# A change to a kernel

A Trainium2 kernel in Tile. Each change is traced through the code before it is run; then its result is given, and at the end why.

## The inputs

From the reference program:

~~~python
D_MODEL = 1024
BATCH = 1
SEQ = 512
DEPTH = 1
DEC_BATCH = 1
DEC_SEQ = 1024
PAST_LEN = 128
D_FF = 2816
MIX_WIDTH = D_MODEL
RG_WIDTH = D_MODEL // 4
RG_HEADS = 4
RG_BW = RG_WIDTH // RG_HEADS
RG_C = 8.0
CONV_W = 4
CONV_LEFT = 2
ATT_HEADS = 4
HEAD_DIM = D_MODEL // 16
ATT_WIDTH = ATT_HEADS * 2 * HEAD_DIM
F_WIDTH = MIX_WIDTH - RG_WIDTH - ATT_WIDTH
F_GROUPS = 4
F_GW = F_WIDTH // F_GROUPS
Q_BLOCK = 128
SPLITS = [RG_WIDTH, 2 * RG_WIDTH, 2 * RG_WIDTH + ATT_WIDTH, 2 * RG_WIDTH + 2 * ATT_WIDTH, 2 * RG_WIDTH + 3 * ATT_WIDTH]
V_OFF = 2 * RG_WIDTH + 2 * ATT_WIDTH
IN_WIDTH = 2 * RG_WIDTH + 3 * ATT_WIDTH + F_WIDTH
ALPHA = (2.0 * DEPTH) ** 0.25
BETA = (8.0 * DEPTH) ** -0.25
LN_EPS = 1e-5
NORM_EPS = 1e-5
kernel_name = 'hymba_rglru_diffattn_fnet_macaron_encoder'
~~~

The reference program's inputs, by name, type and shape:

~~~text
x_prompt: float32 [1, 512, 1024]
x_sample: float32 [1, 1024, 1024]
ln_g: float32 [1, 3, 1024]
ln_b: float32 [1, 3, 1024]
ffn1_wg: float32 [1, 1024, 2816]
ffn1_wu: float32 [1, 1024, 2816]
ffn1_wd: float32 [1, 2816, 1024]
ffn2_wg: float32 [1, 1024, 2816]
ffn2_wu: float32 [1, 1024, 2816]
ffn2_wd: float32 [1, 2816, 1024]
w_in: float32 [1, 1024, 2304]
conv_w: float32 [1, 4, 256]
conv_b: float32 [1, 256]
rg_wa: float32 [1, 2, 4, 64, 64]
rg_ba: float32 [1, 2, 256]
rg_wx: float32 [1, 2, 4, 64, 64]
rg_bx: float32 [1, 2, 256]
rg_lambda: float32 [1, 2, 256]
lambda_qk: float32 [1, 4, 64]
subln_g: float32 [1, 128]
w_out: float32 [1, 1024, 1024]
~~~

## The kernel

This version passes the check below. Parts that the changes do not touch are left out, as marked.

~~~python
import math
from contextlib import ExitStack, contextmanager
from itertools import chain, cycle, islice
import numpy as np
import concourse.bacc as bacc
import concourse.bass as bass
import concourse.tile as tile
from concourse import mybir
from concourse.bass_utils import run_bass_kernel_spmd
from concourse.masks import make_identity
dt = mybir.dt
F32, F32R, F16, BF16 = dt.float32, dt.float32r, dt.float16, dt.bfloat16
AF = mybir.ActivationFunctionType
ALU = mybir.AluOpType
PSUM = bass.MemoryType.PSUM
DRAM = bass.MemoryType.DRAM
P = 128
D = 1024
KD = D // P
FF = 2816
CH = 512
SEQS = (512, 1024)
RG, HEADS, HD = 256, 4, 64
ATT = HEADS * 2 * HD
FW, FGW = 256, 64
ALPHA = 2.0 ** 0.25
EPS = 1e-5
LAM_INIT = 0.8 - 0.6 * math.exp(0.0)
OFF_Q, OFF_K, OFF_V, OFF_F = 2 * RG, 2 * RG + ATT, 2 * RG + 2 * ATT, 2 * RG + 3 * ATT
PASSES = ((0, 0), (0, 1), (1, 0))
DIST0 = 896
NCH, TPC = 3, CH // P
QC = 256
EARLY, LATE = 3, 2
RPACE = lambda n: 2 * n
FIRST = 30
PACE = lambda n: 2 + 2.4 * n + max(0, n - 14) * (0.8 - 2.4)
AHEAD = {(q, h): 2 + ((q, h) == (9, 2)) for q in range(2) for h in range(HEADS)}
RATE = (8, 1)
STORE = lambda nc, t: nc.sync
FN = 256
BATCH = 4
POOLED = lambda t: t % 2 == 0
MIXER = lambda nc, q, qb: nc.vector
LOOK = (2, 3)
CHUNKS = ((0, 0), (1, 0), (1, CH))
SLOTS = {"xt": 6, "w": 5, "x": 6, "p": 2, "a": 5, "b": 2, "d": 2}
TURNS, TURNS_LATE = "axaxapaxaxapx", "apaxaapax"
MIXER_SLOTS = {"r": 2, "m": 4}
FFN_SLOTS = {"t": 6, "h": 5}
MIXER_BANKS = {"big": 3, "mm": 2}
FFN_BANKS = {"up": 4, "big": 2}
ROWS = sum(SEQS) // P
HALF = ROWS // 2
HT = HALF // 2 * P
UNITS = 5
PAIR = 2 * P
NP = FF // PAIR
SEVEN = range(7)
STAGE = 2
PREP = 3
SCRATCH = 2048
SQ_SCALE = 2.0 ** 64
def f32(ap):
    return ap.bitcast(F32)
def run(steps):
    for _ in steps:
        pass
class Steps:
    def __init__(self, *parts):
        self.parts, self.done = chain(*parts), 0
    def __iter__(self):
        return self
    def __next__(self):
        self.done += 1
        return next(self.parts)
def along(steps, others, share):
    for n, _ in enumerate(steps):
        while others.done < int(share(n)):
            next(others, None)
    run(others)
class Kernel:
    def __init__(self, tc, ins, outs):
        self.tc, self.nc, self.ins, self.outs = tc, tc.nc, ins, outs
    def slot(self, tag, shape, dtype=F32):
        if tag == "any":
            tag = next(self.turns)
        elif tag == "any_b":
            tag = next(self.turns_b)
        pool, bufs = (self.shared, SLOTS) if tag in SLOTS else (self.pool, self.slots)
        return pool.tile([P] + shape, dtype, tag=tag, name=tag, bufs=bufs[tag])
    def psum(self, tag, shape):
        return self.ps.tile([P] + shape, F32, tag=tag, name=tag, bufs=self.banks[tag])
    @contextmanager
    def phase(self, name, slots, banks):
        with self.tc.tile_pool(name=name, bufs=1, reuse_waits="tile") as self.pool, \
                self.tc.tile_pool(name=f"{name}_ps", bufs=1, space=PSUM, reuse_waits="tile") as self.ps:
            self.slots, self.banks, self.raw = slots, banks, "r" if "r" in slots else "a"
            yield
    def tiny(self, tag, shape):
        return self.small.tile([P] + shape, F32, tag=tag, name=tag)
    def split(self, hi, lo, src):
        self.nc.scalar.copy(hi, src)
        self.nc.vector.tensor_sub(lo, src, f32(hi))
    def mm3(self, out, lhs, rhs, first, last, onto=False):
        for n, (l, r) in enumerate(PASSES):
            self.nc.tensor.matmul(out, lhs(l), rhs(r), start=first and n == 0, stop=last and n == 2, skip_group_check=onto)
    def weights(self, src):
        _, a, b = src.shape
        raw = self.slot(self.raw, [a, b])
        self.nc.sync.dma_start(raw, src)
        w = self.slot("w", [2, a, b], F32R)
        self.split(w[:, 0], w[:, 1], raw)
        return w
    def transposed(self, xt, col, x):
        ps = self.psum("big", [KD, P])
        for k in range(KD):
            self.nc.tensor.transpose(ps[:, k, :], x[:, k * P:(k + 1) * P], self.ident)
        self.split(xt[0][:, :, col:col + P], xt[1][:, :, col:col + P], ps)
    def load_rows(self, src, tag):
        xs = []
        for row in src:
            x = self.slot(tag, [D])
            self.nc.sync.dma_start(x, row)
            xs.append(x)
        return xs
    def columns(self, rows):
        made = []
        def get():
            if not made:
                made.append([self.slot("xt", [KD, CH], F32R) for _ in range(2)])
                for t, x in enumerate(rows()):
                    self.transposed(made[0], t * P, x)
            return made[0]
        return get
    def columns_to(self, rows, to):
        for t, row in enumerate(rows):
            x, = self.load_rows([row], "p")
            yield
            xt = [self.slot("a", [KD, P], F32R) for _ in range(2)]
            self.transposed(xt, 0, x)
            for l in range(2):
                self.nc.sync.dma_start(f32(to[l])[:, :, t * P:(t + 1) * P], f32(xt[l]))
            yield
    def columns_from(self, src):
        made = []
        def get():
            if not made:
                made.append([self.slot("xt", [KD, CH], F32R) for _ in range(2)])
                for x, l in zip(made[0], src):
                    self.nc.sync.dma_start(f32(x), f32(l))
            return made[0]
        return get
    def ln_params(self, i, tag):
        ps = [self.slot(tag, [D]) for _ in range(2)]
        for p, n in zip(ps, ("ln_g", "ln_b")):
            self.nc.sync.dma_start(p, self.ins[n][0][i:i + 1, :].to_broadcast([P, D]))
        return ps
    def layer_norm(self, rows, sums, params, dst=None, part=range(TPC)):
        nc = self.nc
        for t0 in part[::BATCH]:
            ts = range(t0, min(t0 + BATCH, part.stop))
            n = len(ts)
            st = self.tiny("st", [3, TPC])[:, :, :n]
            mean, var, rs = (st[:, i] for i in range(3))
            if sums.shape[2] > 1:
                nc.vector.tensor_reduce(mean, sums[:, t0:t0 + n], axis=mybir.AxisListType.X, op=ALU.add)
                nc.vector.tensor_scalar(mean, mean, -1.0 / D, None, op0=ALU.mult)
            else:
                nc.vector.tensor_scalar(mean, sums[:, t0:t0 + n, 0], -1.0 / D, None, op0=ALU.mult)
            for t in ts:
                k = t - t0
                nc.scalar.activation(self.slot("b", [D], BF16), rows[t], AF.Square, bias=mean[:, k:k + 1],
                                     accum_out=var[:, k:k + 1])
            nc.vector.tensor_scalar(var, var, 1.0 / D, EPS / ALPHA ** 2, op0=ALU.mult, op1=ALU.add)
            nc.gpsimd.tensor_tensor(rs, var, self.mhalf[:, :n], op=ALU.pow)
            for t in ts:
                a, k = rows[t], t - t0
                nc.vector.scalar_tensor_tensor(a, a, mean[:, k:k + 1], params[0], op0=ALU.add, op1=ALU.mult)
            for t in ts:
                a, k = rows[t], t - t0
                if POOLED(t):
                    nc.scalar.activation(a, a, AF.Identity, scale=rs[:, k:k + 1])
                    nc.gpsimd.tensor_add(a, a, params[1])
                else:
                    nc.vector.scalar_tensor_tensor(a, a, rs[:, k:k + 1], params[1], op0=ALU.mult, op1=ALU.add)
                if dst is not None:
                    STORE(nc, t).dma_start(dst[t], a)
    def seven(self, rows, store, order, add):
        nc = self.nc
        h = KD // 2
        for n, r in order:
            x, y = rows(r)
            xa, xb, ya, yb = x[:, :CH], x[:, CH:], y[:, :CH], y[:, CH:]
            if n == 2:
                add.tensor_tensor(xa, ya, xa, op=ALU.subtract)
            elif n == 3:
                add.tensor_tensor(xa, yb, xa, op=ALU.subtract)
            elif n == 5:
                add.tensor_tensor(ya, yb, ya, op=ALU.subtract)
            elif n == 6:
                add.tensor_tensor(xb, xb, xa, op=ALU.subtract)
            v = (xb, xa, xa, xa, yb, ya, xb)[n]
            ps = self.psum("big", [KD, P])[:, :h]
            for k in range(h):
                nc.tensor.transpose(ps[:, k, :], v[:, k * P:(k + 1) * P], self.ident)
            store(n, r, ps)
            yield
    def operands(self):
        xt = [self.slot("xt", [UNITS, 2, HT], F32R) for _ in range(6)]
        h = KD // 2
        def pieces(n):
            done = 0
            while done < h:
                u = n * h + done
                m = min(h - done, UNITS - u % UNITS)
                yield done, done + m, xt[u // UNITS][:, u % UNITS:u % UNITS + m]
                done += m
        def store(n, r, ps):
            for k0, k1, to in pieces(n):
                to = to[:, :, :, r * P:(r + 1) * P]
                self.split(to[:, :, 0], to[:, :, 1], ps[:, k0:k1])
        def operand(n, k):
            u = n * h + k
            return xt[u // UNITS][:, u % UNITS]
        return pieces, store, operand
    def operands_to(self, rows, scr, order):
        def store(n, r, ps):
            e = self.slot("a", [KD // 2, 2, P], F32R)
            self.split(e[:, :, 0], e[:, :, 1], ps)
            self.nc.sync.dma_start(f32(scr[n])[:, :, :, r * P:(r + 1) * P], f32(e))
        return self.seven(rows, store, order, self.nc.vector)
    def operands_from(self, scr):
        pieces, _, operand = self.operands()
        for n in SEVEN:
            for k0, k1, to in pieces(n):
                self.nc.sync.dma_start(f32(to), f32(scr[n])[:, k0:k1])
        return operand
    def pairs(self, src):
        held = {}
        def get(r):
            if r not in held:
                held.clear()
                held[r] = self.load_rows([src[r], src[r + HALF // 2]], "p")
            return held[r]
        return get
    def ffn(self, n, which, src, dst, scr, first=False, beside=iter(()), staged=iter(()), meanwhile=iter(())):
        nc = self.nc
        h = KD // 2
        wg, wu, wd = (self.ins[f"ffn{n}_{w}"][0] for w in ("wg", "wu", "wd"))
        sums = self.consts.tile([P, 2, HALF, 1], F32, name=f"sums{n}")
        def load(p):
            ws = []
            for w in (wg, wu):
                raw = self.slot("w", [KD, PAIR])
                nc.sync.dma_start(raw, w[:, p * PAIR:(p + 1) * PAIR].rearrange("(k p) f -> p k f", p=P))
                ws.append(raw)
            return ws
        def load_down(p):
            out = []
            for i in range(2):
                f0 = p * PAIR + i * P
                w = self.slot("w", [2, D], F32R)
                for c0 in range(0, D, CH):
                    raw = self.slot("d", [CH])
                    nc.sync.dma_start(raw, wd[f0:f0 + P, c0:c0 + CH])
                    self.split(w[:, 0, c0:c0 + CH], w[:, 1, c0:c0 + CH], raw)
                out.append(w)
            return out
        class Weights:
            def __init__(s, raw, room=None):
                s.room = room or (lambda: self.slot("b", [h, P]))
                s.a11, s.a21 = raw[:, :h, :P], raw[:, :h, P:]
                s.a12, s.a22 = raw[:, h:, :P], raw[:, h:, P:]
            def made(s, k):
                if k == 0:
                    x = s.a12
                elif k == 1:
                    x = s.a11
                elif k == 2:
                    x = s.s1 = s.room()
                    nc.vector.tensor_add(x, s.a21, s.a22)
                elif k == 3:
                    x = s.s2 = s.room()
                    nc.vector.tensor_sub(x, s.s1, s.a11)
                elif k == 4:
                    x = s.s1
                    nc.vector.tensor_sub(x, s.a12, s.s2)
                elif k == 5:
                    x = s.s2
                    nc.vector.tensor_sub(x, s.a11, s.a21)
                else:
                    x = s.a22
                w = self.slot("a", [2, h, P], F32R)
                self.split(w[:, 0], w[:, 1], x)
                return w
        def quarter():
            return self.slot("t", [HT])
        def product(ps, w, k, onto=False):
            for c in range(h):
                x = operand(k, c)
                self.mm3(ps, lambda l: w[:, l, c, :], lambda r: x[:, r], not onto and c == 0, c == h - 1, onto)
        def up(m, w, got, between):
            b = self.psum("up", [CH])[:, :HT]
            product(b, w(), 0)
            yield
            a = self.psum("up", [CH])[:, :HT]
            product(a, w(), 1)
            s = quarter()
            nc.scalar.copy(s, a)
            nc.vector.tensor_add(s, s, b)
            out(m, got, 0, 0, s)
            yield
            c = self.psum("up", [CH])[:, :HT]
            product(c, w(), 2)
            p5 = quarter()
            nc.scalar.copy(p5, c)
            between()
            yield
            product(a, w(), 3, True)
            s = quarter()
            nc.scalar.copy(s, a)
            yield
            product(c, w(), 4, True)
            nc.vector.tensor_add(s, s, c)
            out(m, got, 0, 1, s)
            between()
            yield
            product(a, w(), 5, True)
            nc.scalar.copy(s2 := quarter(), a)
            nc.vector.tensor_add(s2, s2, p5)
            out(m, got, 1, 1, s2)
            between()
            yield
            product(a, w(), 6, True)
            out(m, got, 1, 0, a)
            yield
        def out(m, got, i, j, x):
            if m == 0:
                g = x if (i, j) != (1, 0) else quarter()
                nc.scalar.activation(g, x, AF.Silu)
                got[i, j] = g
            else:
                g = got[i, j]
                nc.vector.tensor_mul(g, g, x)
                ht = self.slot("h", [2, HT], F32R)
                self.split(ht[:, 0], ht[:, 1], g)
                got[i, j] = ht
        def down(got, ws, t, last):
            j, sl = t // 3, slice(t % 3 * P, (t % 3 + 1) * P)
            pd = self.psum("big", [D])
            for dh in range(2):
                cols = slice(dh * CH, (dh + 1) * CH)
                for i in range(2):
                    self.mm3(pd[:, cols], lambda l: got[i, j][:, l, sl], lambda r: ws[i][:, r, cols], i == 0, i == 1)
            acc = {"accum_out": sums[:, half, t, :]} if last else {}
            nc.vector.scalar_tensor_tensor(accs[t], pd, 0.5 / ALPHA, accs[t], op0=ALU.mult, op1=ALU.add, **acc)
        def norm(half, accs, parts):
            params = self.ln_params(which, "p")
            for part in parts:
                self.layer_norm(accs, sums[:, half], params, dst[half * HALF:(half + 1) * HALF], part)
                yield
        def prepared(todo):
            made = []
            def get():
                while todo and len(made) <= PREP:
                    w, k = todo.pop(0)
                    made.append(w.made(k))
                return made.pop(0)
            return get
        ready = iter(())
        if first:
            rows = self.load_rows(src[:HALF], "x")
            raws = load(0)
            _, store, operand = self.operands()
            ready = self.seven(lambda r: rows[r::3], store, [(k, r) for k in SEVEN for r in range(3)], nc.gpsimd)
            run(islice(ready, 6))
        else:
            raws = load(0)
            operand = self.operands_from(scr[0])
        staging = self.operands_to(self.pairs(src[HALF:]), scr[1], [(k, r) for r in range(3) for k in SEVEN])
        norms = accs = None
        for half in range(2):
            tiles = []
            for p in range(NP):
                got = {}
                rooms = [[], []]
                if not p:
                    both = [self.slot("p", [2, h, P]) for _ in raws]
                    rooms = [[iter((b[:, 0], b[:, 1])).__next__] for b in both]
                left = [Weights(r, *room) for r, room in zip(raws, rooms)]
                def between():
                    if tiles:
                        tiles.pop(0)()
                    elif norms:
                        next(norms, None)
                    if STAGE <= p:
                        next(staging, None)
                if p:
                    w = prepared([(x, k) for x in left for k in SEVEN])
                    products = chain(*(up(m, w, got, between) for m in range(2)))
                else:
                    w = prepared([(x, k) for k in SEVEN for x in left])
                    products = chain.from_iterable(zip(up(0, w, got, between), up(1, w, got, between)))
                for i, _ in enumerate(products):
                    if not p and i % 2:
                        run(islice(ready, 3))
                    if i == len(SEVEN) - 1:
                        if p + 1 < NP:
                            raws = load(p + 1)
                        ws = load_down(p)
                while tiles:
                    tiles.pop(0)()
                if p == 0:
                    if norms:
                        run(norms)
                    accs = self.load_rows(src[half * HALF:(half + 1) * HALF], "x")
                next(beside, None)
                order = range(HALF) if p < NP - 1 else (3, 0, 1, 2, 4, 5)
                tiles = [lambda got=got, ws=ws, t=t, last=p == NP - 1: down(got, ws, t, last) for t in order]
            run(staging)
            if half == 0:
                raws = load(0)
                operand = self.operands_from(scr[1])
                for tile in tiles:
                    tile()
                norms = norm(0, accs, [range(0, 3), range(3, 6)])
                staging = staged
            else:
                run(beside)
                norms = norm(1, accs, [range(t, t + 1) for t in order])
                for tile in tiles:
                    next(meanwhile, None)
                    tile()
                    next(norms)
                run(meanwhile)
    def project(self, xts):
        nc = self.nc
        w_in = self.ins["w_in"][0]
        def block(off, out):
            made = []
            def prepare():
                made.append(self.weights(w_in[:, off:off + P].rearrange("(k p) f -> p k f", p=P)))
            def chunk(c):
                xt, w = xts[c](), made[0]
                ps = self.psum("big", [CH])
                for k in range(KD):
                    self.mm3(ps, lambda l: w[:, l, k, :], lambda r: xt[r][:, k, :], k == 0, k == KD - 1)
                q, c0 = CHUNKS[c]
                out(q, slice(c0, c0 + CH), ps)
            return prepare, chunk
        def plain(name, j):
            def out(q, sl, ps):
                e = self.slot("any_b", [CH])
                nc.scalar.copy(e, ps)
                nc.sync.dma_start(self.scr[name, q][j, :, sl], e)
            return out
        def queries_or_keys(h, j):
            sc = HD ** -0.5 * 2.0 ** (2 * (h + 1))
            def out(q, sl, ps):
                e = [self.slot("any_b", [CH], F32R) for _ in range(2)]
                if j == 0:
                    nc.scalar.mul(e[0], ps, sc)
                    nc.vector.scalar_tensor_tensor(e[1], ps, sc, f32(e[0]), op0=ALU.mult, op1=ALU.subtract)
                else:
                    self.split(e[0], e[1], ps)
                for l in range(2):
                    nc.sync.dma_start(f32(self.scr["qk", q, h, j])[l, :, sl], f32(e[l]))
                self.projected.append((h, j, q, sl))
            return out
        def values(j):
            off, made = OFF_V + j * 2 * P, []
            def prepare():
                made.extend(self.weights(w_in[i * CH:(i + 1) * CH, off:off + 2 * P].rearrange("(k p) f -> p k f", p=P))
                            for i in range(2))
            def chunk(c):
                xt = xts[c]()
                q, c0 = CHUNKS[c]
                for t in range(TPC):
                    ps = self.psum("big", [2 * P])
                    for k in range(KD):
                        self.mm3(ps, lambda l: xt[l][:, k, t * P:(t + 1) * P], lambda r: made[k // 4][:, r, k % 4, :],
                                 k == 0, k == KD - 1)
                    e = self.slot("any_b", [2 * P])
                    nc.scalar.copy(e, ps)
                    nc.sync.dma_start(self.scr["v", q][c0 // P + t, :, j * 2 * P:(j + 1) * 2 * P], e)
# ... lines 487 to 491 left out
        for prepare, _ in blocks[:EARLY]:
# ... lines 493 to 501 left out
        for prepare, chunk in blocks[EARLY:-LATE]:
# ... lines 503 to 506 left out
        for prepare, _ in blocks[-LATE:]:
# ... lines 508 to 512 left out
    def rglru_consts(self):
        nc, ins, c = self.nc, self.ins, self.consts
        self.cw = c.tile([P, 4, 2], F32, name="cw")
        self.cb = c.tile([P, 2], F32, name="cb")
        self.ba = c.tile([P, 2, 2, 2], F32, name="ba")
        v = c.tile([P, 6, 4], F32, name="softplus")
        lam = v[:, 5].rearrange("p (a b) -> p a b", a=2)
        for cb in range(2):
            s = slice(cb * P, (cb + 1) * P)
            nc.sync.dma_start(self.cw[:, :, cb], ins["conv_w"][0][:, s].rearrange("j p -> p j"))
            nc.sync.dma_start(self.cb[:, cb:cb + 1], ins["conv_b"][0][s, None])
            for g, n in enumerate(("rg_ba", "rg_bx")):
                nc.sync.dma_start(self.ba[:, :, g, cb], ins[n][0][:, s].rearrange("d p -> p d"))
            nc.sync.dma_start(lam[:, :, cb], ins["rg_lambda"][0][:, s].rearrange("d p -> p d"))
        l4, z, e, s2, poly = v[:, 5], v[:, 0], v[:, 1], v[:, 2], v[:, 3]
        nc.vector.tensor_scalar(z, l4, -1.0, None, op0=ALU.mult)
        nc.vector.tensor_tensor(e, z, l4, op=ALU.min)
        nc.scalar.activation(e, e, AF.Exp)
        nc.vector.tensor_scalar_add(s2, e, 2.0)
        nc.vector.reciprocal(s2, s2)
        nc.vector.tensor_mul(e, e, s2)
        nc.vector.tensor_mul(s2, e, e)
        nc.vector.memset(poly, 1.0 / 17)
        for k in range(15, 0, -2):
            nc.vector.tensor_mul(poly, poly, s2)
            nc.vector.tensor_scalar_add(poly, poly, 1.0 / k)
        nc.vector.tensor_mul(poly, poly, e)
        nc.vector.tensor_scalar(z, z, 0.0, None, op0=ALU.max)
        nc.vector.scalar_tensor_tensor(z, poly, 2.0, z, op0=ALU.mult, op1=ALU.add)
        self.cl = c.tile([P, 2, 2, 2], F32, name="cl")
        for j in range(2):
            nc.vector.tensor_scalar(self.cl[:, j].rearrange("p a b -> p (a b)"), z, (-8.0, 8.0)[j], None, op0=ALU.mult)
# ... lines 545 to 547 left out
        raw = self.slot("r", [2, 2, 2, P])
# ... lines 549 to 611 left out
    def attention_consts(self):
# ... lines 613 to 617 left out
        self.lam = c.tile([P, 4], F32, name="lam")
# ... lines 619 to 625 left out
    def distances(self):
        nc = self.nc
        t, d = (self.slot("m", [DIST0 + SEQS[1]], F16) for _ in range(2))
        nc.gpsimd.iota(t, pattern=[[-1, DIST0 + SEQS[1]]], base=DIST0, channel_multiplier=1, allow_small_or_imprecise_dtypes=True)
        nc.vector.scalar_tensor_tensor(d, t, -1.0, t, op0=ALU.mult, op1=ALU.min)
        return d
    def attention(self, blocks, dist, others):
        nc = self.nc
        JQ = QC // P
        def ready(q, h):
            if q == 1 and h > 0:
                return (1, KD - 1, 0) in self.mixed
            return len(self.projected) >= (2 * NCH * (h + 1) if q == 0 and h < HEADS - 1 else 2 * NCH * (HEADS - 1) + 2)
        def load(q, h):
            while not ready(q, h):
                next(others)
            S = SEQS[q]
            if S > CH:
                qv, kd = self.slot("xt", [4, S], F32R), self.slot("xt", [2, 2, S], F32R)
                qs, vv = qv[:, 0:2], f32(qv[:, 2]).rearrange("p (b e) -> p b e", e=P)
            else:
                qs, kd, vv = self.slot("any", [2, S], F32R), self.slot("w", [2, 2, S], F32R), self.slot("any", [S // P, P])
            packs[q, h] = qs, kd, vv
            for i in range(2):
                s = slice(i * HD, (i + 1) * HD)
                nc.sync.dma_start(f32(qs[s]), f32(self.scr["qk", q, h, 0])[i].rearrange("(c p) s -> p c s", p=HD))
                yield
                for hl in range(2):
                    nc.sync.dma_start(f32(kd[s, hl]), f32(self.scr["qk", q, h, 1])[hl].rearrange("(c p) s -> p c s", p=HD))
                    yield
            nc.sync.dma_start(vv, self.scr["v", q][:, :, h * P:(h + 1) * P].rearrange("t p e -> p t e"))
        packs, chunks, pairs = {}, {}, []
        def scores(q, h, qb):
            S = SEQS[q]
# ... lines 660 to 706 left out
        def values(q, h, qc):
            NB = SEQS[q] // P
# ... lines 709 to 738 left out
        ahead, tails = [], []
# ... lines 740 to 757 left out
    def fnet(self, q, S):
        nc = self.nc
        H, N = S // 2, FN
# ... lines 761 to 777 left out
        ahead = folded(0)
# ... lines 779 to 796 left out
        parts = fourier_parts(S)
        order = [t for tiles, _, _ in parts for t in tiles]
        tabs = []
        def table():
            if order:
                tabs.append(self.slot("r", [2, 2, N], F32R))
                nc.sync.dma_start(f32(tabs[-1]), f32(self.scr["dft", q])[order.pop(0)])
        table()
        for tiles, sl, mirror in parts:
# ... lines 806 to 829 left out
        for cb in range(2):
            for l in range(2):
                nc.sync.dma_start(f32(self.scr["y", q, 6 + cb])[l], f32(ys[cb][l]))
            for c0 in range(0, S, CH):
                self.mixed[q, 6 + cb, c0] = 1
    def out_proj(self, c, src, accs, beside=None):
        nc = self.nc
        w_out = self.ins["w_out"][0]
        q, c0 = CHUNKS[c]
# ... lines 839 to 855 left out
        for dq in range(4):
# ... lines 857 to 872 left out
    def run(self):
        tc, nc, ins = self.tc, self.nc, self.ins
        with ExitStack() as ctx:
            self.consts = c = ctx.enter_context(tc.tile_pool(name="consts", bufs=1))
            self.small = ctx.enter_context(tc.tile_pool(name="small", bufs=4))
            dram = ctx.enter_context(tc.tile_pool(name="dram", bufs=1, space=DRAM))
            self.shared = ctx.enter_context(tc.tile_pool(name="shared", bufs=1))
            self.ident = c.tile([P, P], F32, name="ident")
            make_identity(nc, self.ident)
            self.turns_b = cycle("bd")
            self.mhalf = c.tile([P, 4], F32, name="mhalf")
            nc.vector.memset(self.mhalf, -0.5)
            self.ones = c.tile([P, 1], F32, name="ones")
            nc.vector.memset(self.ones, 1.0)
            self.sums = c.tile([P, NCH, TPC, 4], F32, name="sums")
            self.scr, self.projected, self.mixed = {}, [], {}
            for q, S in enumerate(SEQS):
                for n in ("rx", "rg", "f"):
                    self.scr[n, q] = dram.tile([2, P, S], F32, name=f"{n}_{q}")
                for h in range(HEADS):
                    for j in range(2):
                        self.scr["qk", q, h, j] = dram.tile([2, P, S], F32R, name=f"qk{q}{h}{j}")
                self.scr["v", q] = dram.tile([S // P, P, ATT], F32, name=f"v_{q}")
                for e in range(KD):
                    self.scr["y", q, e] = dram.tile([2, P, S], F32R, name=f"y{q}{e}")
                self.scr["dft", q] = dram.tile(list(ins[f"dft{q}"].shape), F32R, name=f"dft_{q}")
                self.scr["chan", q] = dram.tile(list(ins["chan"].shape[1:]), F32R, name=f"chan_{q}")
            x1 = [dram.tile([P, D], F32, name=f"x1_{i}") for i in range(ROWS)]
            x2 = [dram.tile([P, D], F32, name=f"x2_{i}") for i in range(ROWS)]
            x1p = [dram.tile([P, D], F32, name=f"x1p_{i}") for i in range(TPC)]
            xs = [x[0][t * P:(t + 1) * P, :] for x, S in zip((ins["x_prompt"], ins["x_sample"]), SEQS) for t in range(S // P)]
            outs = [o[0][t * P:(t + 1) * P, :] for o, S in zip(self.outs, SEQS) for t in range(S // P)]
            chunk = lambda rows, c: rows[c * TPC:(c + 1) * TPC]
            def tables():
                yield
                pieces = [(self.scr["chan", q].rearrange("a p n -> p a n"), ins["chan"][q].rearrange("a p n -> p a n"))
                          for q in range(2)]
                pieces += [(self.scr["dft", q][t, :, cs], ins[f"dft{q}"][t, :, cs])
                           for q in range(2) for t in range(ins[f"dft{q}"].shape[0]) for cs in range(2)]
                for n, (to, table) in enumerate(pieces):
                    b = self.slot("b", [2, FN], F32R)
                    nc.gpsimd.dma_start(b, table)
                    nc.sync.dma_start(f32(to), f32(b))
                    if n % 2:
                        yield
            scr = [[[dram.tile([P, KD // 2, 2, HT], F32R, name=f"ops{n}{i}{k}") for k in SEVEN] for i in range(2)] for n in range(2)]
            cols = [dram.tile([P, KD, CH], F32R, name=f"cols{l}") for l in range(2)]
            xts = [self.columns_from(cols)] + [self.columns(lambda c=c: self.load_rows(chunk(x1, c), "x")) for c in range(1, NCH)]
            project = self.project(xts)
            def begun():
                xts[0]()
                yield
                for _ in islice(project, EARLY):
                    yield
            with self.phase("ffn1", FFN_SLOTS, FFN_BANKS):
                self.ffn(1, 0, xs, x1, scr[0], True, tables(), self.columns_to(chunk(x1, 0), cols), begun())
            with self.phase("mixer", MIXER_SLOTS, MIXER_BANKS):
                self.mixer(project, x1, x2, x1p, chunk, scr[1][0])
            with self.phase("ffn2", FFN_SLOTS, FFN_BANKS):
                self.ffn(2, 2, x2, outs, scr[1])
    def mixer(self, project, x1, x2, x1p, chunk, scr):
        self.turns = cycle(TURNS)
        self.rglru_consts()
        self.attention_consts()
        gw = self.rglru_gates()
        recurrent = Steps(*(self.rglru(q, S, gw) for q, S in enumerate(SEQS)))
        run(islice(project, 10))
        dist = self.distances()
        along(islice(project, FIRST - 10), recurrent, RPACE)
        blocks = [[(q, h, b) for h in range(HEADS) for b in range(S // P)] for q, S in enumerate(SEQS)]
        accs = [[] for _ in range(NCH)]
        def norm(c, rows):
            params = self.ln_params(1, "x")
            self.layer_norm(rows, self.sums[:, c], params, chunk(x2, c))
        def first_norm():
            norm(0, self.load_rows(x1p, "x"))
            yield
        order = [(k, r) for r in range(3) for k in SEVEN]
        staging = self.operands_to(self.pairs(x2[:HALF]), scr, order)
        others = Steps(project, self.fnet(0, SEQS[0]), self.fnet(1, SEQS[1]),
                       self.out_proj(0, chunk(x1, 0), None, beside=x1p), first_norm(),
                       self.out_proj(1, chunk(x1, 1), accs[1]))
        along(self.attention(blocks[0] + blocks[1], dist, others), others, PACE)
        norm(1, accs[1])
        run(islice(staging, len(SEVEN)))
        for _ in self.out_proj(2, chunk(x1, 2), accs[2]):
            next(staging, None)
        run(staging)
        norm(2, accs[2])
def _r12(x):
    b = np.asarray(x, np.float32).view(np.uint32).astype(np.uint64)
    b = (b + 0x7FF + ((b >> 12) & 1)) & 0xFFFFF000
    return b.astype(np.uint32).view(np.float32)
def _hi_lo(x):
    hi = _r12(x.astype(np.float32))
    return np.stack([hi, _r12(x - hi)])
def fourier_parts(S):
    if S == 2 * FN:
        return [((0, 1), slice(0, S, 2), None), ((2, 3), slice(1, S, 2), None)]
    assert S == 4 * FN
    return [((0, 1), slice(0, S, 4), None), ((2, 3), slice(2, S, 4), None),
            ((4, 5, 6, 7), slice(1, S // 2, 2), slice(S - 1, S // 2, -2))]
# ... lines 975 to 979 left out
        for tiles, sl, _ in fourier_parts(S):
# ... lines 981 to 993 left out
def kernel(**inputs):
    nc = bacc.Bacc("TRN2", target_bir_lowering=False, num_devices=1, dynamic_dma_scratch_size=SCRATCH)
    arrays, ins = {}, {}
    for name, a in {**inputs, **_tables()}.items():
        a = np.ascontiguousarray(a)
        arrays[f"in_{name}"] = a
        ins[name] = nc.dram_tensor(f"in_{name}", a.shape, dt.from_np(a.dtype), kind="ExternalInput").ap()
    outs = [nc.dram_tensor(f"out_{i}", (1, S, D), F32, kind="ExternalOutput").ap() for i, S in enumerate(SEQS)]
    with tile.TileContext(nc) as tc:
        Kernel(tc, ins, outs).run()
    r = run_bass_kernel_spmd(nc, [arrays], core_ids=[0])
    return tuple(r.results[0][f"out_{i}"] for i in range(2))
~~~

## The check

Each version is built for the chip and then run in the instruction-level simulator with its race detector on. The run must end, and the outputs must be finite and agree with the reference within bounds. A version can fail by a data race, a semaphore race, a deadlock, NaN or inf, wrong values, a read of memory that it has not written, or a refusal by the build. The simulator fills memory that was never written with NaN and refuses most reads of bytes that still belong to an earlier tile. Tile gives a tile its slot at its first write; tiles of one tag take their slots in the order in which the code first writes them, while other ready work may be reordered; a deadlock over slots is found when the kernel is built.

## Change 1, to the kernel above

~~~diff
--- before.py
+++ after.py
@@ -48,8 +48,10 @@
 TURNS, TURNS_LATE = "axaxapaxaxapx", "apaxaapax"
 MIXER_SLOTS = {"r": 2, "m": 4}
 FFN_SLOTS = {"t": 6, "h": 5}
+LATE_SLOTS = {"t": 10, "h": 3}
 MIXER_BANKS = {"big": 3, "mm": 2}
 FFN_BANKS = {"up": 4, "big": 2}
+LATE_BANKS = {"up": 4, "big": 4}
 ROWS = sum(SEQS) // P
 HALF = ROWS // 2
 HT = HALF // 2 * P
@@ -59,6 +61,8 @@
 SEVEN = range(7)
 STAGE = 2
 PREP = 3
+STREAM = 2
+DOWN_AT = (0, 1, 3, 4, 6, 8, 9, 11)
 SCRATCH = 2048
 SQ_SCALE = 2.0 ** 64
 def f32(ap):
@@ -138,7 +142,11 @@
             x, = self.load_rows([row], "p")
             yield
             xt = [self.slot("a", [KD, P], F32R) for _ in range(2)]
-            self.transposed(xt, 0, x)
+            for k0 in range(0, KD, KD // 2):
+                ps = self.psum("big", [KD // 2, P])
+                for k in range(KD // 2):
+                    self.nc.tensor.transpose(ps[:, k, :], x[:, (k0 + k) * P:(k0 + k + 1) * P], self.ident)
+                self.split(xt[0][:, k0:k0 + KD // 2], xt[1][:, k0:k0 + KD // 2], ps)
             for l in range(2):
                 self.nc.sync.dma_start(f32(to[l])[:, :, t * P:(t + 1) * P], f32(xt[l]))
             yield
@@ -170,7 +178,7 @@
                 nc.vector.tensor_scalar(mean, sums[:, t0:t0 + n, 0], -1.0 / D, None, op0=ALU.mult)
             for t in ts:
                 k = t - t0
-                nc.scalar.activation(self.slot("b", [D], BF16), rows[t], AF.Square, bias=mean[:, k:k + 1],
+                nc.scalar.activation(self.slot("a", [D], BF16), rows[t], AF.Square, bias=mean[:, k:k + 1],
                                      accum_out=var[:, k:k + 1])
             nc.vector.tensor_scalar(var, var, 1.0 / D, EPS / ALPHA ** 2, op0=ALU.mult, op1=ALU.add)
             nc.gpsimd.tensor_tensor(rs, var, self.mhalf[:, :n], op=ALU.pow)
@@ -244,11 +252,12 @@
                 held[r] = self.load_rows([src[r], src[r + HALF // 2]], "p")
             return held[r]
         return get
-    def ffn(self, n, which, src, dst, scr, first=False, beside=iter(()), staged=iter(()), meanwhile=iter(())):
+    def ffn(self, n, which, src, dst, scr, wscr, first=False, beside=iter(()), staged=iter(()), meanwhile=iter(())):
         nc = self.nc
         h = KD // 2
         wg, wu, wd = (self.ins[f"ffn{n}_{w}"][0] for w in ("wg", "wu", "wd"))
-        sums = self.consts.tile([P, 2, HALF, 1], F32, name=f"sums{n}")
+        sums = self.consts.tile([P, 2, HALF, 2], F32, name=f"sums{n}")
+        scale = 0.5 / ALPHA
         def load(p):
             ws = []
             for w in (wg, wu):
@@ -256,17 +265,21 @@
                 nc.sync.dma_start(raw, w[:, p * PAIR:(p + 1) * PAIR].rearrange("(k p) f -> p k f", p=P))
                 ws.append(raw)
             return ws
-        def load_down(p):
+        def load_down(p, tag="d", n=CH):
             out = []
             for i in range(2):
                 f0 = p * PAIR + i * P
                 w = self.slot("w", [2, D], F32R)
-                for c0 in range(0, D, CH):
-                    raw = self.slot("d", [CH])
-                    nc.sync.dma_start(raw, wd[f0:f0 + P, c0:c0 + CH])
-                    self.split(w[:, 0, c0:c0 + CH], w[:, 1, c0:c0 + CH], raw)
+                for c0 in range(0, D, n):
+                    raw = self.slot(tag, [n])
+                    nc.sync.dma_start(raw, wd[f0:f0 + P, c0:c0 + n])
+                    self.split(w[:, 0, c0:c0 + n], w[:, 1, c0:c0 + n], raw)
                 out.append(w)
             return out
+        def load_both(p):
+            raw = self.slot("w", [2, D])
+            nc.sync.dma_start(raw, wd[p * PAIR:(p + 1) * PAIR, :].rearrange("(j q) d -> q j d", q=P))
+            return raw
         class Weights:
             def __init__(s, raw, room=None):
                 s.room = room or (lambda: self.slot("b", [h, P]))
@@ -300,7 +313,7 @@
             for c in range(h):
                 x = operand(k, c)
                 self.mm3(ps, lambda l: w[:, l, c, :], lambda r: x[:, r], not onto and c == 0, c == h - 1, onto)
-        def up(m, w, got, between):
+        def up(m, w, got, between, result, fifth=quarter):
             b = self.psum("up", [CH])[:, :HT]
             product(b, w(), 0)
             yield
@@ -309,11 +322,11 @@
             s = quarter()
             nc.scalar.copy(s, a)
             nc.vector.tensor_add(s, s, b)
-            out(m, got, 0, 0, s)
+            out(m, got, 0, 0, s, result)
             yield
             c = self.psum("up", [CH])[:, :HT]
             product(c, w(), 2)
-            p5 = quarter()
+            p5 = fifth()
             nc.scalar.copy(p5, c)
             between()
             yield
@@ -323,19 +336,19 @@
             yield
             product(c, w(), 4, True)
             nc.vector.tensor_add(s, s, c)
-            out(m, got, 0, 1, s)
+            out(m, got, 0, 1, s, result)
             between()
             yield
             product(a, w(), 5, True)
             nc.scalar.copy(s2 := quarter(), a)
             nc.vector.tensor_add(s2, s2, p5)
-            out(m, got, 1, 1, s2)
+            out(m, got, 1, 1, s2, result)
             between()
             yield
             product(a, w(), 6, True)
-            out(m, got, 1, 0, a)
-            yield
-        def out(m, got, i, j, x):
+            out(m, got, 1, 0, a, result)
+            yield
+        def out(m, got, i, j, x, result):
             if m == 0:
                 g = x if (i, j) != (1, 0) else quarter()
                 nc.scalar.activation(g, x, AF.Silu)
@@ -343,65 +356,131 @@
             else:
                 g = got[i, j]
                 nc.vector.tensor_mul(g, g, x)
-                ht = self.slot("h", [2, HT], F32R)
-                self.split(ht[:, 0], ht[:, 1], g)
-                got[i, j] = ht
+                if result:
+                    got[i, j] = self.slot(result, [2, HT], F32R)
+                    self.split(got[i, j][:, 0], got[i, j][:, 1], g)
         def down(got, ws, t, last):
             j, sl = t // 3, slice(t % 3 * P, (t % 3 + 1) * P)
-            pd = self.psum("big", [D])
-            for dh in range(2):
-                cols = slice(dh * CH, (dh + 1) * CH)
-                for i in range(2):
-                    self.mm3(pd[:, cols], lambda l: got[i, j][:, l, sl], lambda r: ws[i][:, r, cols], i == 0, i == 1)
-            acc = {"accum_out": sums[:, half, t, :]} if last else {}
-            nc.vector.scalar_tensor_tensor(accs[t], pd, 0.5 / ALPHA, accs[t], op0=ALU.mult, op1=ALU.add, **acc)
+            parts = 2 if half else 1
+            for dq in range(parts):
+                n = D // parts
+                at = slice(dq * n, (dq + 1) * n)
+                pd = self.psum("big", [n])
+                for c0 in range(0, n, CH):
+                    cols = slice(dq * n + c0, dq * n + c0 + CH)
+                    for i in range(2):
+                        self.mm3(pd[:, c0:c0 + CH], lambda l: got[i, j][:, l, sl], lambda r: ws[i][:, r, cols], i == 0, i == 1)
+                acc = {"accum_out": sums[:, half, t, dq:dq + 1]} if last else {}
+                nc.vector.scalar_tensor_tensor(accs[t][:, at], pd, scale, accs[t][:, at], op0=ALU.mult, op1=ALU.add, **acc)
+        def down_seven(got, raw):
+            a11, a12, a21, a22 = (got[j, i] for i in range(2) for j in range(2))
+            b11, b12, b21, b22 = (raw[:, j, l * CH:(l + 1) * CH] for j in range(2) for l in range(2))
+            made, banks = [], {}
+            def less(to, x, y):
+                nc.vector.tensor_sub(to, x, y)
+                return to
+            def operands(k):
+                if k == 2:
+                    nc.vector.tensor_add(s1, a21, a22)
+                    x, y = s1, less(t1, b12, b11)
+                elif k == 4:
+                    less(s2, s1, a11)
+                    x, y = less(s1, a12, s2), b22
+                elif k == 0:
+                    x, y = a12, b21
+                elif k == 1:
+                    x, y = a11, b11
+                elif k == 3:
+                    x, y = s2, less(t1, b22, t1)
+                elif k == 5:
+                    x, y = less(a21, a11, a21), less(b12, b22, b12)
+                else:
+                    x, y = a22, less(b21, b21, t1)
+                l, r = self.slot("h", [2, HT], F32R), self.slot("a", [2, CH], F32R)
+                self.split(l[:, 0], l[:, 1], x)
+                self.split(r[:, 0], r[:, 1], y)
+                made.append((l, r))
+            order = (2, 4, 0, 1, 3, 5, 6)
+            s1, s2 = (self.slot("b", [HT]) for _ in range(2))
+            t1 = self.slot("d", [CH])
+            operands(order[0])
+            yield
+            for n, k in enumerate(order):
+                if n + 1 < len(order):
+                    operands(order[n + 1])
+                l, r = made.pop(0)
+                chain_, i, d = {2: ("c", 1, 1), 4: ("c", 0, 1), 0: ("b", 0, 0), 1: ("a", 0, 0), 3: ("a", 0, 1), 5: ("a", 1, 1),
+                                6: ("a", 1, 0)}[k]
+                for t in range(3):
+                    onto = (chain_, t) in banks
+                    if not onto:
+                        banks[chain_, t] = self.psum("big", [CH])
+                    ps = banks[chain_, t]
+                    self.mm3(ps, lambda q: l[:, q, t * P:(t + 1) * P], lambda q: r[:, q], not onto, True, onto)
+                    x = accs[i * 3 + t][:, d * CH:(d + 1) * CH]
+                    nc.vector.scalar_tensor_tensor(x, ps, scale, x, op0=ALU.mult, op1=ALU.add)
+                yield
         def norm(half, accs, parts):
             params = self.ln_params(which, "p")
             for part in parts:
-                self.layer_norm(accs, sums[:, half], params, dst[half * HALF:(half + 1) * HALF], part)
-                yield
-        def prepared(todo):
+                self.layer_norm(accs, sums[:, half] if half else sums[:, half, :, :1], params, dst[half * HALF:(half + 1) * HALF], part)
+                yield
+        def prepared(todo, keep):
             made = []
             def get():
                 while todo and len(made) <= PREP:
-                    w, k = todo.pop(0)
+                    w, k, m = todo.pop(0)
                     made.append(w.made(k))
+                    if keep is not None:
+                        nc.sync.dma_start(f32(keep)[:, m * len(SEVEN) + k], f32(made[-1]))
                 return made.pop(0)
             return get
+        def kept(todo):
+            slots, views = [], []
+            def ahead(n=STREAM):
+                while todo and len(slots) < n:
+                    w = self.slot("w", [2, 2, h, P], F32R)
+                    nc.sync.dma_start(f32(w), f32(todo.pop(0)))
+                    slots.append(w)
+            def get():
+                if not views:
+                    ahead(1)
+                    w = slots.pop(0)
+                    views.extend(w[:, i] for i in range(2))
+                    ahead()
+                return views.pop(0)
+            return get, ahead
+        def first_pair(raws, rooms):
+            left = [Weights(r, iter(room).__next__) for r, room in zip(raws, rooms)]
+            return prepared([(x, k, m) for k in SEVEN for m, x in enumerate(left)], None)
         ready = iter(())
         if first:
             rows = self.load_rows(src[:HALF], "x")
             raws = load(0)
             _, store, operand = self.operands()
             ready = self.seven(lambda r: rows[r::3], store, [(k, r) for k in SEVEN for r in range(3)], nc.gpsimd)
-            run(islice(ready, 6))
         else:
             raws = load(0)
             operand = self.operands_from(scr[0])
+        both = lambda w, got, result: chain.from_iterable(zip(*(up(m, w, got, between, result) for m in range(2))))
+        last = (3, 0, 1, 2, 4, 5)
+        half, tiles = 0, []
         staging = self.operands_to(self.pairs(src[HALF:]), scr[1], [(k, r) for r in range(3) for k in SEVEN])
-        norms = accs = None
-        for half in range(2):
-            tiles = []
+        def between():
+            if tiles:
+                tiles.pop(0)()
+            if STAGE <= p:
+                next(staging, None)
+        with self.phase(f"ffn{n}a", FFN_SLOTS, FFN_BANKS):
+            run(islice(ready, 6))
             for p in range(NP):
                 got = {}
-                rooms = [[], []]
-                if not p:
-                    both = [self.slot("p", [2, h, P]) for _ in raws]
-                    rooms = [[iter((b[:, 0], b[:, 1])).__next__] for b in both]
-                left = [Weights(r, *room) for r, room in zip(raws, rooms)]
-                def between():
-                    if tiles:
-                        tiles.pop(0)()
-                    elif norms:
-                        next(norms, None)
-                    if STAGE <= p:
-                        next(staging, None)
                 if p:
-                    w = prepared([(x, k) for x in left for k in SEVEN])
-                    products = chain(*(up(m, w, got, between) for m in range(2)))
+                    left = [Weights(r) for r in raws]
+                    w = prepared([(x, k, m) for m, x in enumerate(left) for k in SEVEN], wscr[p])
+                    products = chain(*(up(m, w, got, between, "h") for m in range(2)))
                 else:
-                    w = prepared([(x, k) for k in SEVEN for x in left])
-                    products = chain.from_iterable(zip(up(0, w, got, between), up(1, w, got, between)))
+                    products = both(first_pair(raws, [[t[:, 0], t[:, 1]] for t in (self.slot("p", [2, h, P]) for _ in raws)]), got, "h")
                 for i, _ in enumerate(products):
                     if not p and i % 2:
                         run(islice(ready, 3))
@@ -409,31 +488,59 @@
                         if p + 1 < NP:
                             raws = load(p + 1)
                         ws = load_down(p)
-                while tiles:
-                    tiles.pop(0)()
+                run(tile() for tile in tiles)
                 if p == 0:
-                    if norms:
-                        run(norms)
-                    accs = self.load_rows(src[half * HALF:(half + 1) * HALF], "x")
+                    accs = self.load_rows(src[:HALF], "x")
                 next(beside, None)
-                order = range(HALF) if p < NP - 1 else (3, 0, 1, 2, 4, 5)
-                tiles = [lambda got=got, ws=ws, t=t, last=p == NP - 1: down(got, ws, t, last) for t in order]
+                order = range(HALF) if p < NP - 1 else last
+                tiles = [lambda got=got, ws=ws, t=t, end=p == NP - 1: down(got, ws, t, end) for t in order]
             run(staging)
-            if half == 0:
-                raws = load(0)
-                operand = self.operands_from(scr[1])
-                for tile in tiles:
-                    tile()
-                norms = norm(0, accs, [range(0, 3), range(3, 6)])
-                staging = staged
-            else:
-                run(beside)
-                norms = norm(1, accs, [range(t, t + 1) for t in order])
-                for tile in tiles:
-                    next(meanwhile, None)
-                    tile()
-                    next(norms)
-                run(meanwhile)
+            raws = load(0)
+            operand = self.operands_from(scr[1])
+            run(tile() for tile in tiles)
+        half, staging = 1, staged
+        norms = norm(0, accs, [range(0, 3), range(3, 6)])
+        get, ahead = kept([wscr[p][:, c:c + 2] for p in range(1, NP) for c in range(0, 2 * len(SEVEN), 2)])
+        def between():
+            if p == 0:
+                next(norms, None)
+            if STAGE <= p:
+                next(staging, None)
+        with self.phase(f"ffn{n}b", LATE_SLOTS, LATE_BANKS):
+            steps = iter(())
+            for p in range(NP):
+                got = {}
+                result = "a" if p == NP - 1 else None
+                if p:
+                    fifth = lambda: self.slot("d", [HT])
+                    products = chain(*(up(m, get, got, between, result, fifth) for m in range(2)))
+                else:
+                    products = both(first_pair(raws, [[self.slot(t, [h, P]) for t in "bd"] for _ in raws]), got, result)
+                for i, _ in enumerate(products):
+                    if i in DOWN_AT:
+                        next(steps, None)
+                    if i == 8:
+                        if p < NP - 1:
+                            raw = load_both(p)
+                        else:
+                            ws = load_down(p, "p", D)
+                        if p == 0:
+                            ahead()
+                run(steps)
+                if p == 0:
+                    run(norms)
+                    accs = self.load_rows(src[HALF:], "x")
+                next(beside, None)
+                if p < NP - 1:
+                    steps = down_seven(got, raw)
+            run(staging)
+            run(beside)
+            norms = norm(1, accs, [range(t, t + 1) for t in last])
+            for t in last:
+                next(meanwhile, None)
+                down(got, ws, t, True)
+                next(norms)
+            run(meanwhile)
     def project(self, xts):
         nc = self.nc
         w_in = self.ins["w_in"][0]
@@ -924,12 +1031,11 @@
                 yield
                 for _ in islice(project, EARLY):
                     yield
-            with self.phase("ffn1", FFN_SLOTS, FFN_BANKS):
-                self.ffn(1, 0, xs, x1, scr[0], True, tables(), self.columns_to(chunk(x1, 0), cols), begun())
+            wscr = [dram.tile([P, 2 * len(SEVEN), 2, KD // 2, P], F32R, name=f"left{p}") for p in range(NP)]
+            self.ffn(1, 0, xs, x1, scr[0], wscr, True, tables(), self.columns_to(chunk(x1, 0), cols), begun())
             with self.phase("mixer", MIXER_SLOTS, MIXER_BANKS):
                 self.mixer(project, x1, x2, x1p, chunk, scr[1][0])
-            with self.phase("ffn2", FFN_SLOTS, FFN_BANKS):
-                self.ffn(2, 2, x2, outs, scr[1])
+            self.ffn(2, 2, x2, outs, scr[1], wscr)
     def mixer(self, project, x1, x2, x1p, chunk, scr):
         self.turns = cycle(TURNS)
         self.rglru_consts()
~~~

### Trace

1. Hunks in order.
   - Constants: `LATE_SLOTS` (t 10, h 3), `LATE_BANKS` (up 4, big 4), `STREAM`, `DOWN_AT`.
   - `columns_to`: two psum tiles `[4, P]` in place of one `[8, P]`.
   - `layer_norm`: the Square scratch moves from tag "b" to tag "a" (2048 B in a 4096 B slot).
   - `ffn`: takes `wscr`; `sums` widens to `[P, 2, 6, 2]`; `load_down` is parameterised; `load_both` is new.
   - `up`/`out`: take `result` and `fifth`. `down`: two one-bank parts in the second half.
   - `down_seven`: new; uses h, a, b, d, w and "big".
   - `norm`, `prepared(keep)`, `kept`, `first_pair`: changed or new.
   - The loop is split into phases a and b.
   - `run`: makes DRAM tiles `left{p}` and passes them to both ffns.

2. Names and closures. `up` calls the `between` it is passed, and `both` looks that name up when called; it is bound before each first call. `half` is 0 until the last phase-a `run(tile() for tile in tiles)` has run, then 1. `norm(0, accs, ...)` binds the old `accs` as an argument. Before `with self.phase(f"ffn{n}a"...)` only tags x, w and xt are used, all in `SLOTS`, so no pool is missing. `staging` is lazy. This closes.

3. Space. Shared: xt 6×16384 + w 5×8192 + x 6×4096 + p 2×4096 + a 5×4096 + b 2×2048 + d 2×2048 = 200704 B. Phase a: 6×1536 + 5×3072 = 24576. Phase b: 10×1536 + 3×3072 = 24576, the same. Each `sums` tile goes from 48 to 96 B, 64 B in all after 32-byte padding. Shared plus phase is 225280; 224 KiB less the 2048 scratch is 227328. The visible constants are under 1.5 KB (ident 512, `self.sums` 192, the two `sums` 192, four `st` 256, a few small tiles). `attention_consts` is left out, so the exact total cannot be formed. The growth is 64 B.

4. PSUM in phase b. Are all "big" tiles one bank? `down` takes n=512, `down_seven` `[CH]`, `columns_to` 4×128=512: one bank each. `seven` still asks for `[KD, P]`, two banks, but `ready` and the first `staging` are finished in phase a, and the phase-b `staging` is `columns_to`. 4+4=8 banks. This closes for the printed users; `project`, reached from `begun`, is partly left out.

5. Does the algebra of `down_seven` hold? `a12=got[1,0]` is feature half 1, row half 0, matching `down`'s `got[i, j]`; `raw[:, j]` is feature half j, because of `(j q) d -> q j d`. With P1..P7 the Winograd products: k=2 gives (a21+a22)(b12-b11)=P5, k=4 gives P3, k=0 P2, k=1 P1, k=3 P6, k=5 (a11-a21)(b22-b12)=P7, k=6 a22·(b21-t2)=-P4. Chain c adds P5 into (1,1), then P5+P3 into (0,1). Chain b puts P2 in (0,0). Chain a puts P1 in (0,0), P1+P6 in (0,1), P1+P6+P7 in (1,1), P1+P6+P7-P4 in (1,0). The totals are exactly C11, C12, C22, C21.

6. In-place overwrites. k=4 overwrites `s1` after k=2 was split. k=3 turns t1 into t2. k=5 overwrites a21 and b12, not needed afterwards. k=6 overwrites b21, whose last other use was k=0. Tile orders each overwrite behind the earlier reads of the same tile. No stale read.

7. Accumulation while reading partial sums. The first matmul of a chain has start=True, later ones start=False in the same bank. The Trainium skill's PSUM page says that a matmul without `first_mm` adds where the bit is set, that vector accesses leave the bits alone, and that a synchronised mid-group read is allowed. Each `[CH]` tile owns its bank, so no other start clears it.

8. "big" slots. Chain c holds 3 through k=4; b's three follow as c's are released; a's three hold from k=1 to k=6, leaving one spare. `columns_to` takes one at a time and its split frees it. At most four are live at once, so no cycle forms.

9. Tag "t". At p=0 nine tiles are written in all. At p=1: four old `got`, four new by i=6, then temporaries at products 8 and 10 make ten. The temporary at 12 reuses a released slot, the old four being last read at i=9. p5 is in "d" by `fifth`. It fits.

10. Tags "d", "b", "h". d: t1 lives to the k=6 operands at i=9; the first p5 (product 2) ends at product 5, the second comes at product 9. Two suffice. b: s1 and s2 only, with `tables` after `run(steps)`. h: two ahead of three.

11. Tag "w", five slots. p=0: two raws, one `load_both`, two streams by `ahead()`: five. Middle p at i=8: old raw, current stream, two ahead, new raw: five; the next stream waits for products 8 and 9 or for k=6. Last p: old raw, three streams and two down weights make six. The sixth waits for products 8 and 9, whose matmuls need neither the sixth tile nor a later stream (`todo` is empty). No cycle.

12. Tag "a". At p=0 `prepared` holds up to four plus the one in use, and the norm scratch takes a turn; its inputs come from phase-a work, so it finishes. At p=10 four `got` tiles sit in "a" with one r tile left (k=6, ending at i=11). `columns_to` has eight steps from p=2, six per p, finished in p=3. In the tail, four held plus one cycling through raw weights and norm scratch.

13. Does the norm scratch in "a" disturb the mixer? `first_norm` runs among `others`, beside attention, which draws "a" through "any". The deciding lines of `attention`, `scores`, `values`, `fnet` and `out_proj` are left out. The scratch lives for one activation; it can fail if all five are held there by tiles with later users.

14. Who writes `wscr` before reading? Phase a writes index m*7+k for p=1..10, all 14 of each. `kept` reads pairs 0,2,..,12 of the same p; consumption is m-major, k ascending, as in `chain(up(0), up(1))`. `wscr[0]` is never read. ffn2 rewrites the tiles, ordered by Tile on the DRAM tile. Shapes `[P,2,4,128]` match.

15. `sums`. Half 0 writes column 0 and reads `[:, :, :1]`; half 1 writes both columns through `dq` in the last p, and the reduce adds them. `order` became `last`, the same tuple, and each part follows its own row. Nothing unwritten is read.

16. Forecast. No certain fault appears. The riskiest new access is the six-tile point of "w" in the last pair, closed by products 8 and 9 releasing the stream. What remains open is the "a" scratch inside the mixer, which could deadlock in unseen lines, and the 64 bytes of growth. A pass is the likelier result.

Verdict before the run: it passes the check (chance of passing: 77 in 100).

### Result

The version passed the check. It also gave the right result on a Trainium2 chip.

## Why change 1 passed

A near version deadlocked:

~~~text
DeadlockException: Deadlock detected!
Tile p_267 (needed by I-364, InstTensorTensor from kernel.py::298) is waiting for a slot of tag 'p' (without tag= or offset=, a tile's tag is its name) of pool 'shared' (bufs=2); all of that tag's slots are held by p_266, p_268.
Tile b_879 (needed by I-880, InstTensorTensor from kernel.py::295) is waiting for a slot of tag 'b' (without tag= or offset=, a tile's tag is its name) of pool 'shared' (bufs=2); all of that tag's slots are held by b_715, b_721.
[cut]
~~~

From that version to this one:

~~~diff
--- before.py
+++ after.py
@@ -451,7 +451,6 @@
                 return views.pop(0)
             return get, ahead
-        def first_pair(raws, tags):
-            rooms = [iter([self.slot(t, [h, P]) for t in tags]) for _ in raws]
-            left = [Weights(r, room.__next__) for r, room in zip(raws, rooms)]
+        def first_pair(raws, rooms):
+            left = [Weights(r, iter(room).__next__) for r, room in zip(raws, rooms)]
             return prepared([(x, k, m) for k in SEVEN for m, x in enumerate(left)], None)
         ready = iter(())
@@ -482,5 +481,5 @@
                     products = chain(*(up(m, w, got, between, "h") for m in range(2)))
                 else:
-                    products = both(first_pair(raws, "pp"), got, "h")
+                    products = both(first_pair(raws, [[t[:, 0], t[:, 1]] for t in (self.slot("p", [2, h, P]) for _ in raws)]), got, "h")
                 for i, _ in enumerate(products):
                     if not p and i % 2:
@@ -517,5 +516,5 @@
                     products = chain(*(up(m, get, got, between, result, fifth) for m in range(2)))
                 else:
-                    products = both(first_pair(raws, "bd"), got, result)
+                    products = both(first_pair(raws, [[self.slot(t, [h, P]) for t in "bd"] for _ in raws]), got, result)
                 for i, _ in enumerate(products):
                     if i in DOWN_AT:
~~~

The riskiest place is tag "p" in early pair 0, which has `"p": 2`. Both `Weights` objects need an `s1` and an `s2`, and `[(x, k, m) for k in SEVEN for m, x in enumerate(left)]` interleaves them. The writes run: first `s1`, second `s1`, first `s2`. Each `s1` is still to be read to form its `s2` and to be rewritten at k=4.

In the near version each room was its own "p" tile, four for two slots. The message says `p_267`, needed by the `InstTensorTensor` at `kernel.py::298`, waits while `p_266` and `p_268` hold both. These are likely the first `s2` and the two `s1`. Neither `s1` can be released before that `s2` exists, so the wait is circular.

The version that passes takes `self.slot("p", [2, h, P])` once per raw and hands out `t[:, 0]` and `t[:, 1]`. That is two tiles of 4096 B, and writing `s2` asks for no new slot. The kernel before the change did the same with `both` and `b[:, 0], b[:, 1]`.

The wait for `b_879` is likely downstream: pair 1's rooms default to "b" and its work follows pair 0.

Rule, from the code and message: tiles simultaneously needed under one tag must not exceed its bufs. The deadlock was found at build, so the near version reached no chip. The passing version was also right on a chip.

The trace in hindsight. No step counted the "p" rooms of early pair 0, the place where the near version broke; step 3 only sizes "p". The forecast of a pass therefore rested on other checks, of which steps 9 and 11 count correctly.

Step 12 is false in "four `got` tiles sit in "a" with one r tile left (k=6, ending at i=11)": in the last pair `got` takes its "a" tiles at i=8, 11, 12 and 13, so only two exist by i=11. Step 10 is false in "b: s1 and s2 only": late pair 0 also gives each of its two `Weights` a "b" room.

Step 13 rested on left-out mixer lines, and steps 3 and 4 partly did. The result settles those doubts: the space fits, and the "a" scratch causes no deadlock.

To carry over. When a change moves where scratch for interleaved objects comes from, list the first writes in code order and count the tiles of each tag still needed at each one against its bufs. Two views of one tile take one slot, where two tiles take two.
